# A change to a kernel

A Trainium2 kernel in raw Bass. Each change is traced through the code before it is run; then its result is given, and at the end why.

## The inputs

From the reference program:

~~~python
D_MODEL = 1024
BATCH = 1
SEQ = 256
DEPTH = 2
DEC_BATCH = 8
DEC_SEQ = 1
PAST_LEN = 1024
PAGE_SIZE = 128
N_POOL_LAYERS = (DEPTH + 1) // 2
N_NSA_LAYERS = DEPTH // 2
POOL_WINDOWS = (2, 4, 8, 16)
N_POOL_GROUPS = len(POOL_WINDOWS)
POOL_GROUP = D_MODEL // N_POOL_GROUPS
POOL_BUF = max(POOL_WINDOWS) - 1
N_HEADS = 16
HEAD_DIM = D_MODEL // N_HEADS
N_KV_HEADS = 4
GQA = N_HEADS // N_KV_HEADS
CMP_BLOCK = 32
SLC_BLOCK = 64
SLC_TOPK = 16
WINDOW = 512
Q_BLOCK = 64
N_BRANCH = 3
KV_W = N_KV_HEADS * HEAD_DIM
Q_W = N_HEADS * HEAD_DIM
NSA_IN_COLS = Q_W + 6 * KV_W + N_BRANCH * N_HEADS
FORCE_BONUS = 1000.0
D_FF = 3584
N_EXPERTS = 8
TOP_K = 2
EPS = 1e-6
NEG = -1e30
kernel_name = 'pool_nsa_hybrid_decode_step'
_drawn_inputs = setup_inputs
def setup_inputs(seed: int = 0) -> dict:
    key = jax.random.key(seed)
    k = jax.random.split(key, 24)
    f32 = jnp.float32
    n_pages = PAST_LEN // PAGE_SIZE
    n_used = DEC_BATCH * n_pages
    n_phys = n_used + n_used // 4
    win_buf = min(WINDOW, PAST_LEN)
    def nrm(kk, shape, s):
        return jax.random.normal(kk, shape, f32) * s
    page_table = jax.random.permutation(k[5], n_phys)[:n_used].astype(jnp.int32).reshape(DEC_BATCH, n_pages)
    return {
        'x_prompt': nrm(k[0], (BATCH, SEQ, D_MODEL), 1.0),
        'x_sample': nrm(k[1], (DEC_BATCH, DEC_SEQ, D_MODEL), 1.0),
        'state_pool': nrm(k[2], (N_POOL_LAYERS, DEC_BATCH, POOL_BUF, D_MODEL), 1.0),
        'cache_kv': nrm(k[3], (N_NSA_LAYERS, n_phys, PAGE_SIZE, 4, N_KV_HEADS, HEAD_DIM), 1.0),
        'state_win': nrm(k[4], (N_NSA_LAYERS, DEC_BATCH, win_buf, 2, N_KV_HEADS, HEAD_DIM), 1.0),
        'page_table': page_table,
        'norm_mix': 1.0 + nrm(k[6], (DEPTH, D_MODEL), 0.05),
        'w_pool': nrm(k[7], (N_POOL_LAYERS, N_POOL_GROUPS, POOL_GROUP, POOL_GROUP), POOL_GROUP ** -0.5),
        'pool_scale': 0.5 + nrm(k[8], (N_POOL_LAYERS, D_MODEL), 0.05),
        'w_nsa_in': nrm(k[9], (N_NSA_LAYERS, D_MODEL, NSA_IN_COLS), D_MODEL ** -0.5),
        'w_cmp_k': (1.0 + nrm(k[10], (N_NSA_LAYERS, CMP_BLOCK, N_KV_HEADS), 0.1)) / CMP_BLOCK,
        'w_cmp_v': (1.0 + nrm(k[11], (N_NSA_LAYERS, CMP_BLOCK, N_KV_HEADS), 0.1)) / CMP_BLOCK,
        'w_nsa_out': nrm(k[12], (N_NSA_LAYERS, Q_W, D_MODEL), Q_W ** -0.5),
        'norm_ffn': 1.0 + nrm(k[13], (DEPTH, D_MODEL), 0.05),
        'w_ffn_gate': nrm(k[14], (N_POOL_LAYERS, D_MODEL, D_FF), D_MODEL ** -0.5),
        'w_ffn_up': nrm(k[15], (N_POOL_LAYERS, D_MODEL, D_FF), D_MODEL ** -0.5),
        'w_ffn_down': nrm(k[16], (N_POOL_LAYERS, D_FF, D_MODEL), D_FF ** -0.5),
        'w_router': nrm(k[17], (N_NSA_LAYERS, D_MODEL, N_EXPERTS), D_MODEL ** -0.5),
        'w_moe_gate': nrm(k[18], (N_NSA_LAYERS, N_EXPERTS, D_MODEL, D_FF), D_MODEL ** -0.5),
        'w_moe_up': nrm(k[19], (N_NSA_LAYERS, N_EXPERTS, D_MODEL, D_FF), D_MODEL ** -0.5),
        'w_moe_down': nrm(k[20], (N_NSA_LAYERS, N_EXPERTS, D_FF, D_MODEL), D_FF ** -0.5),
        'norm_final': 1.0 + nrm(k[21], (D_MODEL,), 0.05),
    }
def setup_inputs(seed=0):
    import zlib
    import numpy as np
    out = dict(_drawn_inputs(seed))
    spreads = {}
    factors = {'w_cmp_k': 8.0, 'w_cmp_v': 6.163}
    for name, (base, spread) in spreads.items():
        noise = np.random.default_rng([zlib.crc32(name.encode()), seed]).standard_normal(out[name].shape)
        drawn = base * np.exp(spread * noise) if base else spread * noise
        out[name] = __import__('jax').numpy.asarray(drawn.astype(out[name].dtype))
    for name, factor in factors.items():
        out[name] = (out[name] * factor).astype(out[name].dtype)
    return out
~~~

## The kernel

This version passes the check below. Parts that the changes do not touch are left out, as marked.

~~~python
from contextlib import ExitStack
import numpy as np
import concourse.bass as bass
from concourse import mybir
F32 = mybir.dt.float32
I32 = mybir.dt.int32
U32 = mybir.dt.uint32
ALU = mybir.AluOpType
ACT = mybir.ActivationFunctionType
AX = mybir.AxisListType.X
P = 128
D = 1024
NC = D // P
TP = 256
TS = 8
# ... lines 16 to 20 left out
NH, NKV, GQA, HD = 16, 4, 4, 64
# ... lines 22 to 25 left out
NPAGE = PAST // PAGE
# ... lines 27 to 35 left out
NE = 8
FG = 512
NG = DFF // FG
FS = FG // P
NSLOT = 7
TILE = NC * FG
TT = T // 3
CT = 32
NT = 3
BAND0 = P + POOL_BUF + 1
BAND = BAND0 + P + 2 * TS
CAP = NT * CT
ITEM_TILES = (3, 2, 3, 3, 2, 3, 3, 2)
LT = ITEM_TILES[-1]
# ... lines 50 to 55 left out
LOOP0 = NE - 1
GATE, UP, DOWN = range(3)
NK = 8
EXPERT_TILES = 3 * NK
PART_AT = (0, 2048)
PART_W = (512, 384)
PART_R = (4, 3)
HW = sum(PART_W)
SLOPES = np.exp2(-8.0 * np.arange(1, NH + 1, dtype=np.float32) / NH).astype(np.float32)
def constants():
# ... lines 66 to 68 left out
    out["ident"] = np.eye(P)
# ... lines 70 to 111 left out
    before = np.zeros((P, TS))
    before[TS:] = np.repeat(np.eye(TS), POOL_BUF, axis=0) * np.tile(np.arange(POOL_BUF) >= POOL_BUF + 1 - w, TS)[:, None] / w
    return np.concatenate([full[:P, :BAND0], full[P:, P:], own, before], axis=1)
def const_columns():
    at, cols = 0, {}
    for name, a in constants().items():
        cols[name] = (at, a.shape[1])
        at += a.shape[1]
    return cols, at
class Steps:
    def __init__(self, eng, sem):
        self.eng, self.sem, self.n, self.per, self.it = eng, sem, 0, 0, None
    def __call__(self, ins):
        ins.then_inc(self.sem, 1)
        self.n += 1
    def settle(self):
        if self.it is None:
            self.eng.wait_ge(self.sem, self.n)
        else:
            self.eng.wait_ge(self.sem, self.it * self.per + self.n)
# ... lines 132 to 140 left out
def build(nc, x_prompt, x_sample, state_pool, cache_kv, state_win, page_table, norm_mix, w_pool, pool_scale,
# ... lines 142 to 146 left out
    with ctx:
        def sb(name, shape, dt=F32):
            return ctx.enter_context(nc.sbuf_tensor(name, shape, dt))
        def sem(name):
            return ctx.enter_context(nc.semaphore(name))
        mm = nc.tensor.matmul
        tr = nc.tensor.transpose
        Q_SLOT0 = (DENSE_TILES + 3) % NSLOT
        cols, n_const = const_columns()
        n_const -= 4 * BAND
        cst = sb("cst", [P, n_const])
        def K(name, rows=P):
            a, n = cols[name]
            return cst[0:rows, a:a + n]
        ident = K("ident")
# ... lines 162 to 179 left out
        banks = ctx.enter_context(nc.psum_tensor("banks", [P, 8, 512], F32))
        def carve(base, *sizes):
            out, at = [], 0
            for n in sizes:
                out.append(base[:, at:at + n])
                at += n
            assert at <= base.shape[1], (at, base.shape)
# ... lines 187 to 237 left out
        PT = [arena[:, at:at + 512] for at in (0, 512, 6 * T, 10 * T)]
# ... lines 239 to 252 left out
        msg = msg_f.rearrange("p (t n) -> p t n", t=NT)
        mh = mh_f.rearrange("p (t n) -> p t n", t=NT)
# ... lines 255 to 272 left out
        consts_in, vecs_in, xin, xsin, states_in, wpool_in, band_in, small_in, wcmp_in = (
            sem(n) for n in ("consts_in", "vecs_in", "xin", "xsin", "states_in", "wpool_in", "band_in", "small_in",
                             "wcmp_in"))
        tile_in = [sem(f"tile_in{s}") for s in range(NK)]
        kv_in = [sem(f"kv_in{k}") for k in range(12)]
        stage_in = [sem(f"stage_in{i}") for i in range(3)]
        stored, rows_moved = sem("stored"), sem("rows_moved")
        g_in, rows_ready = sem("g_in"), sem("rows_ready")
        xt_ps, xt_act, xt_dve, tok_sums, tok_root, vec_ps, vec_sb, wkT_ps, wkT_sb, wb_ready = (
            sem(n) for n in ("xt_ps", "xt_act", "xt_dve", "tok_sums", "tok_root", "vec_ps", "vec_sb", "wkT_ps", "wkT_sb",
                             "wb_ready"))
        sq_ready, sq_added, ms_ready, rms_ready, h_ready = (sem(n) for n in (
            "sq_ready", "sq_added", "ms_ready", "rms_ready", "h_ready"))
        band_ready, pool_ps, pool_act, pool_dve, mixed, pool_added = (sem(n) for n in ("band_ready", "pool_ps", "pool_act", "pool_dve", "mixed", "pool_added"))
        gu_ps, silu_done, hid_done, down_ps, ffn_added = (sem(n) for n in (
            "gu_ps", "silu_done", "hid_done", "down_ps", "ffn_added"))
        proj_ps, gate_scaled, proj_dve, nat_ps, nat_act, nat_dve, gates_ps, gate_e, gates_ready = (sem(n) for n in (
            "proj_ps", "gate_scaled", "proj_dve", "nat_ps", "nat_act", "nat_dve", "gates_ps", "gate_e", "gates_ready"))
        qz_zero, qz_ready, cp_ready, vcp_ps, vcp_sb, rep_ps, vcz_ready, cs_ps, cs_in, cs_exp, cs_w = (
            sem(n) for n in ("qz_zero", "qz_ready", "cp_ready", "vcp_ps", "vcp_sb", "rep_ps", "vcz_ready", "cs_ps",
                             "cs_in", "cs_exp", "cs_w"))
        kt_ps, kt_act, kt_dve, sc_done, comp_ps, comp_read, picked_all, xc_ps, kc_act, kc_dve, kc_used = (sem(n) for n in (
            "kt_ps", "kt_act", "kt_dve", "sc_done", "comp_ps", "comp_read", "picked_all", "xc_ps", "kc_act", "kc_dve", "kc_used"))
        dec_max, dec_exp, imp_in, imp_ps, gd_ps, dec_sum, dec_scaled, cr_sb, vd_ps = (sem(n) for n in (
            "dec_max", "dec_exp", "imp_in", "imp_ps", "gd_ps", "dec_sum", "dec_scaled", "cr_sb", "vd_ps"))
        ps_ps, ps_in, ps_max, ps_exp, pw_ready, pt_ps, pt_sb, pv_done, o_sb = (sem(n) for n in (
            "ps_ps", "ps_in", "ps_max", "ps_exp", "pw_ready", "pt_ps", "pt_sb", "pv_done", "o_sb"))
# ... lines 300 to 307 stand in the diff
        od_nat, odt_ps = sem("od_nat"), sem("odt_ps")
        xw_ready, rt_ps, xn_norm = sem("xw_ready"), sem("rt_ps"), sem("xn_norm")
        rows_sb, xg_in, xe_half = sem("rows_sb"), sem("xg_in"), sem("xe_half")
        ident_in = sem("ident_in")
        dve_steps, filled, wq_ready = sem("dve_steps"), sem("filled"), sem("wq_ready")
        KV_TILE0 = DENSE_TILES
        Q_TILE0 = KV_TILE0 + 3
        O_TILE0 = Q_TILE0 + 2
        assert O_TILE0 + 2 == USES_BEFORE * NSLOT
# ... lines 317 to 324 left out
        def wait_tile(eng, t):
            eng.wait_ge(tile_in[t % NSLOT], 16 * (t // NSLOT + 1) + (16 if t >= O_TILE0 else 0))
        def wait_expert_tile(eng, i, kind, k):
            old = 0 if k >= NSLOT else 16 * USES_BEFORE + extra(k)
            eng.wait_ge(tile_in[k], i * (16 * 3) + (old + 16 * (kind + 1)))
# ... lines 330 to 336 left out
        def expert_view(kind, k):
            if kind != DOWN:
                return ring_f[:, 4 * HW * k:4 * HW * (k + 1)]
            part, q = divmod(k, 4)
            n = PART_R[part] * D
            at = part * 4 * PART_R[0] * D + q * n
            return ring_f[:, at:at + n]
        def used(i, kind, k):
            return i * EXPERT_TILES + (kind * NK + k + 1)
        def tiles_before(i):
            if isinstance(i, int):
                return sum(ITEM_TILES[:i])
            return i * LT + (sum(ITEM_TILES[:LOOP0]) - LOOP0 * LT)
        def part_tiles_before(i):
# ... lines 351 to 363 stand in the diff
            return 16 * (TS if VALUE_CHUNK[k] < NPAGE else 1) + (part_value(k // 2) if k % 2 == 0 else 0)
        GCOL = QW + 6 * KVW
        w_in_v = w_nsa_in[0].rearrange("(c p) n -> p c n", p=P)
        block = ctx.enter_context(nc.Block())
        @block.sync
        def _(sp):
            sp.dma_start(cst[:, 0:2 * P], consts[:, 0:2 * P]).then_inc(ident_in, 16)
            sp.dma_start(x_nat, x_prompt[0].rearrange("(j p) d -> p j d", p=P)).then_inc(xin, 16)
            sp.dma_start(samp[0:TS, :], x_sample.rearrange("b q d -> (b q) d")).then_inc(xsin, 16)
# ... lines 373 to 380 left out
            def load_pages(b, half, dst, c0, c1, done):
                for n in range(4):
                    at = b * NPAGE + half * 4 + n
                    pid = sp.value_load(pages[0:1, at:at + 1], min_val=0, max_val=cache_kv.shape[1] - 1)
                    src = cache_kv[0, bass.ds(pid, 1)].rearrange("o t s k d -> (o t) (s k d)")
                    sp.dma_start(dst[:, n], src[:, c0:c1]).then_inc(done, 16)
# ... lines 387 to 395 left out
            def value_chunk(k):
                c = VALUE_CHUNK[k]
                dst = vchunk[k].rearrange("p (b n) -> p b n", b=TS)
                if c < NPAGE:
                    for b in range(TS):
                        at = b * NPAGE + c
                        pid = sp.value_load(pages[0:1, at:at + 1], min_val=0, max_val=cache_kv.shape[1] - 1)
                        src = cache_kv[0, bass.ds(pid, 1)].rearrange("o t s k d -> (o t) (s k d)")
                        sp.dma_start(dst[:, b], src[:, 3 * KVW:4 * KVW]).then_inc(kv_in[k], 16)
                else:
                    rows = slice(P * (c - NPAGE), P * (c - NPAGE + 1))
                    sp.dma_start(dst, state_win[0, :, rows, 1].rearrange("b p k d -> p b (k d)")).then_inc(kv_in[k], 16)
            def out_tile(n):
                t = O_TILE0 + n
                for k2 in range(2):
                    r0 = (2 * n + k2) * GQA * HD
                    sp.dma_start(slot_view(t % NSLOT, "down")[HD * k2:HD * (k2 + 1)],
                                 w_nsa_out[0, r0:r0 + GQA * HD].rearrange("(g d) n -> d g n", d=HD)
                                 ).then_inc(tile_in[t % NSLOT], 16)
            for t in range(DENSE_TILES + 5):
# ... lines 416 to 434 left out
                sp.dma_start(slot_view(s, shape), src).then_inc(tile_in[s], 16)
# ... lines 436 to 464 left out
                    sp.wait_ge(kt_ps, 8 * (k // 2 + 1))
                value_chunk(k)
            for n in range(2):
                sp.wait_ge(vd_ps, 2 * (n + 1))
                out_tile(n)
            def expert_tile(i, kind, k, weights):
                if kind == UP:
                    sp.wait_ge(tile_used, used(i, GATE, k))
                elif kind == DOWN:
# ... lines 474 to 480 stand in the diff
                        expert_tile(i, kind, k, weights)
            first = [w[0, 0] for w in (w_moe_gate, w_moe_up, w_moe_down)]
            for k in range(4):
                sp.wait_ge(vd_ps, 2 * (k + 3))
                expert_tile(0, GATE, k, first)
            sp.wait_ge(pt_ps, 32)
            expert_tile(0, GATE, 4, first)
            sp.wait_ge(wo_ps, NC)
            for k in range(5, NK):
                expert_tile(0, GATE, k, first)
            for kind in (UP, DOWN):
# ... lines 492 to 495 left out
            def chosen(i):
                return sp.value_load(items[0:1, i:i + 1] if isinstance(i, int) else items[0:1, bass.ds(i, 1)],
                                     min_val=0, max_val=NR * NE - 1)
            sp.wait_ge(table_ready, 1)
            for i in range(1, LOOP0):
# ... lines 501 to 503 left out
            with sp.Fori(LOOP0, count) as i:
# ... lines 505 to 515 left out
        def _(gp):
# ... lines 517 to 542 left out
            for j in range(2):
                rows = slice(j * P, (j + 1) * P)
                gp.dma_start(new_kv_prompt[0, 0, rows].rearrange("t s k d -> t (s k d)"), kvn[:, j, 0:4 * KVW]
                             ).then_inc(stored, 16)
                gp.dma_start(new_win_prompt[0, 0, rows].rearrange("t s k d -> t (s k d)"), kvn[:, j, 4 * KVW:]
# ... lines 548 to 561 left out
            def fetch_rows(i, nt):
                gp.wait_ge(rows_sb, i + 1)
                gp.wait_ge(xe_ps, i + 1)
                gp.indirect_dma_start(out=xg[0:CT * nt, :], out_offset=None, in_=h_rows,
                                      in_offset=bass.IndirectOffsetOnAxis(ap=rows_of[0:CT * nt, 0:1], axis=0)
                                      ).then_inc(xg_in, 16)
            gp.wait_ge(stored, 16 * 10)
            for i in range(LOOP0):
                fetch_rows(i, ITEM_TILES[i + 1])
            gp.wait_ge(xg_in, 16 * LOOP0)
            gp.dma_start(g_final[0:TT, :], bc(norm_final, 0, TT)).then_inc(xg_in, 16)
        @block.tensor
        def _(pe):
# ... lines 575 to 588 left out
            for c in range(NC):
                for j in range(2):
                    tr(banks[:, c, j * P:(j + 1) * P], x_nat[:, j, c * P:(c + 1) * P], ident)
                tr(banks[:, c, TP:T], samp[0:TS, c * P:(c + 1) * P], ident[0:TS, 0:TS]).then_inc(xt_ps, 1)
            pe.wait_ge(vecs_in, 6 * 16)
            pe.wait_ge(xt_dve, 1)
            tr(banks[:, 0, 0:48], vec_rows[:, :], ident[0:48, 0:48]).then_inc(vec_ps, 1)
            pe.wait_ge(band_ready, 1)
            for c in (1, 2, 3, 4, 5, 6, 7, 0):
# ... lines 598 to 603 left out
                mm(banks[:, c, 0:BAND0], x_nat[:, 0, c * P:(c + 1) * P], band[:, c // 2, 0:BAND0],
                   start=True, stop=False, skip_group_check=True)
            pe.wait_ge(band_ready, 3)
            pe.wait_ge(states_in, 16)
            def pool_chunk(c):
                mm(banks[:, c, P:TP], x_nat[:, 1, c * P:(c + 1) * P], band[:, c // 2, BAND0:BAND0 + P],
                   start=False, stop=False, skip_group_check=True)
                mm(banks[:, c, TP:T + TS], samp[:, c * P:(c + 1) * P], band[:, c // 2, BAND0 + P:],
                   start=False, stop=True, skip_group_check=True).then_inc(pool_ps, 1)
# ... lines 613 to 688 left out
            for n in range(N_PROJ):
# ... lines 690 to 696 left out
                if n == N_PROJ - 1:
                    pe.wait_ge(small_in, 3 * 16)
                    w, rows = w_gates[:, :, :], 48
                else:
# ... lines 701 to 703 left out
                    w, rows = slot_view(t % NSLOT, "up"), P
                for c in range(NC):
# ... lines 706 to 711 left out
                    else:
                        at = c * FG + (n - 12) % GQA * P
                        lhs = wq[(n - 12) // GQA][:, at:at + P]
                    last = mm(banks[0:rows, n % 4, 0:T], lhs, hT[:, c], start=(c == 0), stop=(c == NC - 1))
                last.then_inc(proj_ps, 1)
            pe.wait_ge(cp_ready, 3)
            for a in range(2):
                last = tr(banks[0:NCMP_P, 7, P * a:P * (a + 1)], vcp[:, a, :], ident)
            last.then_inc(vcp_ps, 1)
            pe.wait_ge(proj_dve, 12)
            for w in range(9):
                j, quad = divmod(w, 3)
                rows = P if j < 2 else TS
# ... lines 725 to 728 left out
                for c in range(4):
                    last = tr(banks[0:rows, 4 + w % 4, c * P:(c + 1) * P], zkv[:, 4 * quad + c, j * P:j * P + rows],
                              ident)
# ... lines 732 to 734 left out
            for j in range(3):
                rows = P if j < 2 else TS
                last = tr(banks[0:rows, 5, 48 * j:48 * (j + 1)], gz[0:48, j * P:j * P + rows], ident[0:48, 0:48])
# ... lines 738 to 740 left out
            for b in range(TS):
                last = tr(banks[:, b // 4, P * (b % 4):P * (b % 4 + 1)],
                          cmp_rows[:, 2 * b:2 * b + 2].rearrange("p m d -> p (m d)"), ident)
# ... lines 744 to 764 left out
            def compressed_scores():
                pe.wait_ge(kc_act, 4)
                pe.wait_ge(kc_dve, 4)
                for j in range(2):
                    for a in range(2):
                        for i in range(4):
                            b, rows = 2 * i + j, slice(32 * i, 32 * (i + 1))
                            last = mm(banks[rows, 3, 32:32 + NCMP_D], qz[:, a, b, rows], kcT[b // 4][:, b % 4, a],
                                      start=False, stop=(j == 1 and a == 1), skip_group_check=True)
                last.then_inc(kc_used, 1)
            def key_round(r):
# ... lines 776 to 778 left out
                for i in range(4):
                    if r:
                        pe.wait_ge(kt_dve if i % 2 else kt_act, 2 * (r - 1) + i // 2 + 1)
                    for c in range(4):
                        last = tr(banks[:, 4 + i, P * c:P * (c + 1)], kpart[p][:, i, c, P * a:P * (a + 1)], ident)
                    last.then_inc(kt_ps, 1)
            def score_round(r):
# ... lines 786 to 795 left out
                for i in range(4):
                    rows = slice(32 * i, 32 * (i + 1))
                    last = mm(banks[rows, piece, :], qz[:, a, 2 * i + j, rows], KT[:, r % 2, i], start=(j == 0 and a == 0),
                              stop=(j == 1 and a == 1), skip_group_check=True)
# ... lines 800 to 820 left out
            for i in range(2):
                last = tr(banks[:, 7, P * i:P * (i + 1)], pcp_f[:, P * i:P * (i + 1)], ident)
# ... lines 823 to 838 left out
            def prompt_transposes(pair):
                m, a, g, i = where(pair)
                for k2 in range(2):
# ... lines 842 to 845 left out
                    for r in range(2):
                        for t in range(i + 1):
                            at = (r * (i + 1) + t) * P
                            last = tr(banks[:, 2 + k2, at:at + P], PR[:, n % 8, r, t * P:(t + 1) * P], ident)
                    last.then_inc(pt_ps, 1)
            def prompt_values(pair):
                m, a, g, i = where(pair)
                if i == 0:
                    if m >= 2:
                        pe.wait_ge(o_sb, m - 1)
                    mm(banks[:, m % 2, 0:TP], vcz[:, m], pcT, start=True, stop=False, skip_group_check=True)
                pe.wait_ge(pt_sb, 2 * pair + 2)
                for r, kind in enumerate((VS_, VW_)):
                    for t in range(i + 1):
                        for k2 in range(2):
                            half = slice(HD * k2, HD * (k2 + 1))
                            at = (r * (i + 1) + t) * P
                            c0 = kind * KVW + (2 * a + k2) * HD
                            last = mm(banks[half, m % 2, i * P:(i + 1) * P], kvn[:, t, c0:c0 + HD],
                                      PT[(2 * pair + k2) % 4][:, at:at + P], start=False, stop=(r == 1 and t == i),
                                      skip_group_check=True)
                            if r == 1 and t == i:
                                last.then_inc(pv_done, 1)
            def compressed_value_rows():
                for b in range(TS):
                    x, z = divmod(b, 2)
                    for a in range(2):
                        last = mm(banks[32 * x:32 * (x + 1), 6, KVW * z + P * a:KVW * z + P * (a + 1)],
                                  vcT[b // 4][:, b % 4, a], ident, start=True, stop=True, skip_group_check=True)
                last.then_inc(pdt_ps, 1)
            def compressed_weight_columns():
                pe.wait_ge(imp_in, 1)
                for x in range(4):
                    last = mm(banks[32 * x:32 * (x + 1), 3, 0:32], sc_c, ident[:, 32 * x:32 * (x + 1)],
                              start=True, stop=True, skip_group_check=True)
                last.then_inc(pdt_ps, 1)
            def selected_weight_columns():
                pe.wait_ge(dec_scaled, 1)
                for c in range(8):
                    last = tr(banks[:, c // 4, (c % 4) * P:(c % 4 + 1) * P], sc_s[:, c * P:(c + 1) * P], ident)
                    if c % 4 == 3:
                        last.then_inc(pdt_ps, 1)
            def window_weight_columns():
                pe.wait_ge(dec_scaled, 2)
                for c in range(4):
                    last = tr(banks[:, 7, c * P:(c + 1) * P], sc_w[:, c * P:(c + 1) * P], ident)
                last.then_inc(pdt_ps, 1)
            def own_weight_columns():
                pe.wait_ge(pdt_sb, 6)
                for r in range(2):
                    last = tr(banks[0:TS, 7, P * r:P * (r + 1)], pn[:, r, :], ident)
                last.then_inc(pdt_ps, 1)
            def decode_values(k):
                outs = [banks[32 * x:32 * (x + 1), 6, :] for x in range(4)]
                cols = [slice(32 * x, 32 * (x + 1)) for x in range(4)]
                if k == 0:
                    pe.wait_ge(pdt_sb, 5)
                    for x in range(4):
                        mm(outs[x], PcT[cols[x], :], vcn[cols[x]], start=True, stop=False, skip_group_check=True)
                if k == VALUE_CHUNK.index(NPAGE):
                    pe.wait_ge(pdt_sb, 6)
                if k < 12:
# ... lines 908 to 910 left out
                    for x in range(4):
                        last = mm(outs[x], prob[:, cols[x]], vchunk[k][:, 512 * x:512 * (x + 1)], start=False, stop=False,
                                  skip_group_check=True)
                    last.then_inc(vd_ps, 1)
                else:
                    pe.wait_ge(pdt_sb, 7)
                    for r, kind in enumerate((VS_, VW_)):
                        for z in range(2):
                            for x in range(4):
                                last = mm(banks[cols[x], 6, KVW * z:KVW * (z + 1)], PnT[0:TS, r, cols[x]],
                                          kvs[0:TS, kind * KVW:(kind + 1) * KVW], start=False, stop=(r == 1),
                                          skip_group_check=True)
                    last.then_inc(vd_ps, 1)
            def decode_outputs():
                pe.wait_ge(od_nat, 1)
                for n in range(4):
                    last = tr(banks[:, 7, P * n:P * (n + 1)], odn[:, P * n:P * (n + 1)], ident)
# ... lines 928 to 952 left out
            def after_out(c):
# ... lines 954 to 956 left out
                for j in range(NTC):
                    last = mm(banks[0:TT, 7, NE * j:NE * (j + 1)], xw[:, c, j * TT:(j + 1) * TT], router[:, c, :],
                              start=(c == 0 and j == 0), stop=(c == NC - 1), skip_group_check=True)
# ... lines 960 to 968 left out
                for j in range(NTC):
                    last = tr(banks[0:TT, 1 + j, (c % 4) * P:(c % 4 + 1) * P], xw[:, c, j * TT:(j + 1) * TT], ident)
# ... lines 971 to 985 left out
            for j in range(NTC):
                last = tr(banks[0:TT, 0, j * P:(j + 1) * P], rms[:, j * TT:(j + 1) * TT], ident)
# ... lines 988 to 997 left out
            def gather(nt):
                cap = CT * nt
# ... lines 1000 to 1005 left out
                last.then_inc(xe_ps, 1)
            def rows_of_next(i):
                pe.wait_ge(P_ready, i + 2)
                for j in range(NTC):
                    for t in range(LT):
                        for hf in range(2):
                            q = 2 * hf + t
                            last = mm(banks[CT * q:CT * (q + 1), 4, :], Pm[0:TT, j, CT * t:CT * (t + 1)],
                                      xn[0:TT, j, 512 * hf:512 * (hf + 1)], start=(j == 0), stop=(j == NTC - 1),
                                      skip_group_check=True)
                last.then_inc(xe_ps, 1)
            def turn_next(i):
                pe.wait_ge(rows_sb, i * 1 + 1)
                for b in range(4):
                    last = tr(banks[:, 5, P * b:P * (b + 1)], xg[:, P * b:P * (b + 1)], ident)
                last.then_inc(xe_ps, 1)
            def turn_rows(i, nt):
                cap = CT * nt
                pe.wait_ge(xg_in, i * 16 + 16)
                for c in range(NC):
                    last = tr(banks[:, 4 + c // 4, (c % 4) * cap:(c % 4 + 1) * cap],
                              xg[0:cap, c * P:(c + 1) * P], ident[0:cap, 0:cap])
                last.then_inc(xe_ps, 1)
            keep_clock(2, 4)
            pe.wait_ge(xn_act, 5)
            pe.wait_ge(xn_dve, 1)
            pe.wait_ge(P_ready, 1)
            gather(ITEM_TILES[0])
            mm(banks[:, 5, 0:P], ones, ident, start=True, stop=True).then_inc(so_ps, NC)
            def products(kind, c, t, w):
                for part in range(2):
                    for q in range(4):
                        at = PART_AT[part] + PART_W[part] * q
# ... lines 1039 to 1055 stand in the diff
                    if c == 0 and not first:
                        pe.wait_ge(xe_sb, i * 2 + 2)
                    wait_expert_tile(pe, i, GATE, c)
                    for t in range(nt):
                        last = products(GATE, c, t, expert_view(GATE, c))
                        if c == NC - 1 and t < nt - 1:
                            last.then_inc(mgu_ps, 1)
                    last.then_inc(tile_used, 1)
                    if not first:
                        scatter(i - 1, before, c)
            def up_stage(i, first, nt, after):
                for c in range(NC):
                    wait_expert_tile(pe, i, UP, c)
                    for t in range(nt):
                        if c == 0:
                            pe.wait_ge(msilu, tiles_before(i) + (t + 1))
# ... lines 1072 to 1079 stand in the diff
                            pe.wait_ge(so_added, i * NC + NC)
                        pe.wait_ge(G_ready, i + 1)
                        if isinstance(i, int):
                            pe.wait_ge(P_ready, i + 2)
                            for j in range(NTC):
                                last = mm(banks[0:CT * after, 6, 400:401], Pm[0:TT, j, 0:CT * after],
                                          K("token", TT)[:, j:j + 1], start=(j == 0), stop=(j == NTC - 1))
                        for j in range(NTC):
                            last = mm(banks[0:CT * nt, 7, j * TT:(j + 1) * TT], Gm[0:TT, j, 0:CT * nt], ident[0:TT, 0:TT],
                                      start=True, stop=True)
                        last.then_inc(gt_ps, 1)
                    if c == 3 and not isinstance(i, int):
                        rows_of_next(i)
            def down_products(k, nt, places):
                part, q4 = divmod(k, 4)
                w = expert_view(DOWN, k).rearrange("p (r n) -> p r n", n=D)
                for r in range(PART_R[part]):
# ... lines 1097 to 1123 stand in the diff
                        turn_rows(i, after)
                    if k == 3 and not isinstance(i, int):
                        turn_next(i)
                    if not isinstance(i, int) and k < 6:
                        if k == 5:
                            pe.wait_ge(xe_sb, i * 2 + 4)
                        rows_of_x(k)
            def scatter(i, nt, c):
                if c == 0:
                    pe.wait_ge(gt_sb, i + 1 if isinstance(i, int) else i * 2 + (2 - LOOP0))
                    pe.wait_ge(yn_sb, i + 1 if isinstance(i, int) else i * 2 + (2 - LOOP0))
                if c >= 2:
                    pe.wait_ge(so_added, i * NC + (NC + c - 1))
                for q in range(4):
                    at = c * P + CT * q
                    last = mm(banks[CT * q:CT * (q + 1), 6 + c % 2, 0:T], ynat[0:CT * nt, at:at + CT], GT[0:CT * nt, :],
                              start=True, stop=True, skip_group_check=True)
                last.then_inc(so_ps, 1)
            def rows_of_x(w):
                j, hf = divmod(w, 2)
                for c in range(4):
                    mm(banks[0:TT, w, c * P:(c + 1) * P], xT[:, 4 * hf + c, j * TT:(j + 1) * TT], ident,
                       start=(c == 0), stop=(c == 3), skip_group_check=True)
# ... lines 1147 to 1150 left out
            for i in range(LOOP0):
                item(i, i == 0, ITEM_TILES[i], ITEM_TILES[i - 1], ITEM_TILES[i + 1])
            pe.wait_ge(table_ready, 1)
            count = pe.value_load(n_items[0:1, 0:1], min_val=NE, max_val=MAXI)
            with pe.Fori(LOOP0, count) as i:
                item(i, False, LT, NT, LT)
                keep_clock(1, 7)
                pe.wait_ge(gt_sb, i * 2 + (2 - LOOP0))
                pe.wait_ge(yn_sb, i * 2 + (1 - LOOP0))
            for j in range(NTC):
                mm(banks[0:TT, 2 * j, :], GT[0:64, j * TT:(j + 1) * TT], ynat[0:64, 0:512],
                   start=False, stop=True, skip_group_check=True).then_inc(yt_ps, 1)
                mm(banks[0:TT, 2 * j + 1, :], GT2[64:P, j * TT:(j + 1) * TT], ynat[64:P, 512:1024],
                   start=False, stop=True, skip_group_check=True).then_inc(yt_ps, 1)
        @block.scalar
        def _(act):
# ... lines 1167 to 1187 left out
            for c in range(5, NC):
                act.wait_ge(xt_ps, c + 1)
                nc.scalar.copy(xT[:, c], banks[:, c, 0:T]).then_inc(xt_act, 1)
# ... lines 1191 to 1205 left out
            for w in range(0, 9, 2):
                act.wait_ge(nat_ps, w + 1)
                j, quad = divmod(w, 3)
                dst = kvn[:, j, 512 * quad:512 * (quad + 1)] if j < 2 else kvs[0:TS, 512 * quad:512 * (quad + 1)]
                nc.scalar.copy(dst, banks[0:(P if j < 2 else TS), 4 + w % 4, :]).then_inc(nat_act, 1)
# ... lines 1211 to 1214 left out
            for dst, x in ((kcT[0], 0), (vcT[0], 1)):
                for hf in range(2):
                    v = banks[HD * hf:HD * (hf + 1), 0, :].rearrange("p (b n s a k) -> p b a n s k", b=4, n=16, s=2, a=2)
                    for k2 in range(2):
                        nc.scalar.copy(dst[HD * k2:HD * (k2 + 1), :, :, 16 * hf:16 * (hf + 1)], v[:, :, :, :, x, k2]
                                       ).then_inc(kc_act, 1)
            for r in range(ROUNDS):
                for i in (0, 2):
# ... lines 1223 to 1225 left out
                    nc.scalar.copy(KT[:, r % 2, i], banks[:, 4 + i, :]).then_inc(kt_act, 1)
                if r == 0:
                    act.wait_ge(cs_ps, 1)
                    nc.scalar.copy(pc_turned, banks[:, 1, :]).then_inc(cr_sb, 1)
# ... lines 1230 to 1239 left out
            nc.scalar.copy(pcT, banks[:, 7, 0:TP]).then_inc(pdt_sb, 1)
            act.wait_ge(pdt_ps, 2)
            nc.scalar.copy(vcn, banks[:, 6, :].rearrange("p (z n) -> p z n", z=2)).then_inc(pdt_sb, 1)
            act.wait_ge(pdt_ps, 3)
            nc.scalar.copy(PcT, banks[:, 3, 0:32]).then_inc(pdt_sb, 1)
            for q in range(2):
                act.wait_ge(pdt_ps, q + 4)
                nc.scalar.copy(hT[:, 2 + 2 * q:4 + 2 * q, 0:2 * P], banks[:, q, :].rearrange("p (m n) -> p m n", m=2)
# ... lines 1248 to 1250 left out
            for p in range(18):
# ... lines 1252 to 1259 left out
                if p >= 2:
                    width = 2 * P * (p % 2 + 1)
                    for q in (2 * p - 4, 2 * p - 3):
# ... lines 1263 to 1265 left out
                        nc.scalar.copy(PT[q % 4][:, 0:width], banks[:, 2 + q % 2, 0:width]).then_inc(pt_sb, 1)
                if p == 3:
                    act.wait_ge(pdt_ps, 6)
                    nc.scalar.copy(PwT_f, banks[:, 7, :]).then_inc(pdt_sb, 1)
                if p == 5:
                    act.wait_ge(pdt_ps, 7)
                    nc.scalar.copy(PnT_f[0:TS, :], banks[0:TS, 7, 0:2 * P]).then_inc(pdt_sb, 1)
                if p == 14:
                    act.wait_ge(vd_ps, 13)
                    nc.scalar.copy(odn, banks[:, 6, :]).then_inc(od_nat, 1)
            def rows_out(hf, j):
                nc.scalar.copy(xn[0:TT, j, 512 * hf:512 * (hf + 1)], banks[0:TT, 1 + j, :]).then_inc(xn_act, 1)
# ... lines 1278 to 1291 left out
            def xe_copies(nt, first=False):
                cap = CT * nt
                for hf in range(2):
                    if first:
                        act.wait_ge(xe_ps if hf else xe_half, 1)
                    nc.scalar.copy(xe[:, 4 * hf:4 * hf + 4, 0:cap],
                                   banks[:, 4 + (3 if first else 1) * hf, 0:4 * cap].rearrange("p (c s) -> p c s", c=4)).then_inc(xe_sb, 1)
            xe_copies(ITEM_TILES[0], True)
            def item(i, nt, after):
                for t in range(nt):
                    if t < nt - 1:
                        act.wait_ge(mgu_ps, part_tiles_before(i) + (t + 1))
                    else:
                        act.wait_ge(tile_used, used(i, GATE, NK - 1))
                    for part in range(2):
                        a = PART_W[0] * part
                        last = fn(msg[:, t, a:a + PART_W[part]], banks[:, 2 * t + part, 0:PART_W[part]], ACT.Silu)
                    last.then_inc(msilu, 1)
                if not isinstance(i, int):
                    fn(y_rms[0:TT, 0:1], eps[0:TT, 0:1], ACT.Sqrt)
                if isinstance(i, int):
                    act.wait_ge(gt_ps, i + 1)
                    act.wait_ge(xg_in, i * 16)
                    nc.scalar.copy(rows_of[0:CT * after, :], banks[0:CT * after, 6, 400:401]).then_inc(rows_sb, 1)
# ... lines 1316 to 1327 stand in the diff
                else:
                    act.wait_ge(xe_ps, i * 2 + (LOOP0 + 3 - 2 * LOOP0))
                    turned = banks[:, 5, :].rearrange("p (c h s) -> p c h s", c=4, h=2)
                    for hf in range(2):
                        nc.scalar.copy(xe[:, 4 * hf:4 * hf + 4, 0:CT * LT], turned[:, :, hf]).then_inc(xe_sb, 1)
                act.wait_ge(tile_used, i * EXPERT_TILES + EXPERT_TILES)
                for hf in range(2):
                    if hf and not isinstance(i, int):
                        act.wait_ge(gt_sb, i * 2 + (2 - LOOP0))
                    last = nc.scalar.copy(ynat[0:64, 512 * hf:512 * (hf + 1)], banks[64 * hf:64 * (hf + 1), 6, :])
                    if hf == 0 and not isinstance(i, int):
                        last.then_inc(yn_sb, 1)
                if nt == 3:
                    for h in range(4):
                        q = (h + 2) % 4
                        last = nc.scalar.copy(ynat[64:96, 256 * h:256 * (h + 1)], banks[CT * q:CT * (q + 1), 7, 0:256])
                last.then_inc(yn_sb, 1)
            for i in range(LOOP0):
                item(i, ITEM_TILES[i], ITEM_TILES[i + 1])
            act.wait_ge(table_ready, 1)
            count = act.value_load(n_items[0:1, 0:1], min_val=NE, max_val=MAXI)
            with act.Fori(LOOP0, count) as i:
                item(i, LT, LT)
# ... lines 1351 to 1358 left out
        def _(dve):
# ... lines 1360 to 1460 left out
            def order_queries(q):
                wait_tile(dve, Q_TILE0 + q)
                src = slot_view(Q_SLOT0 + q, "up").rearrange("p c (k g d) -> p c k g d", k=2, g=GQA)
                dst = wq[q].rearrange("p (c g k d) -> p c g k d", c=NC, g=GQA, k=2)
                if q:
                    dve.wait_ge(wq_ready, 2)
                for k2 in range(2):
                    V.tensor_copy(dst[:, :, :, k2, :], src[:, :, k2]).then_inc(wq_ready, 1)
            dve.wait_ge(qz_zero, 3)
            def compress_prompt():
                dve.wait_ge(proj_dve, 4)
                for s, kind in enumerate((KC_, VC_)):
                    for a in range(2):
                        at = (2 * s + a) * TP
                        step(tt(sc_s[:, at:at + TP].rearrange("p (n c) -> p n c", n=NCMP_P),
# ... lines 1476 to 1501 left out
            for w in range(1, 9, 2):
                dve.wait_ge(nat_ps, w + 1)
                j, quad = divmod(w, 3)
                dst = kvn[:, j, 512 * quad:512 * (quad + 1)] if j < 2 else kvs[0:TS, 512 * quad:512 * (quad + 1)]
                V.tensor_copy(dst, banks[0:(P if j < 2 else TS), 4 + w % 4, :]).then_inc(nat_dve, 1)
            dve.wait_ge(proj_dve, 20)
            qz0 = 12 * T + 8 * T
            for a in range(2):
                for k2 in range(2):
                    at = qz0 + a * TS * P + (2 * a + k2) * GQA
                    base = arena[HD * k2:HD * (k2 + 1), at:at + GQA]
                    dst = bass.AP(base.tensor, base.offset, [list(base.ap[0]), [P + NH, TS], [1, GQA]])
                    step(V.tensor_copy(dst, qT[HD * k2:HD * (k2 + 1), a, :, TP:T].rearrange("p g b -> p b g")))
# ... lines 1515 to 1558 left out
            def compressed_columns():
                dve.wait_ge(xc_ps, 2)
                for dst, x in ((kcT[1], 0), (vcT[1], 1)):
                    for hf in range(2):
                        v = banks[HD * hf:HD * (hf + 1), 1, :].rearrange("p (b n s a k) -> p b a n s k", b=4, n=16, s=2, a=2)
                        for k2 in range(2):
                            V.tensor_copy(dst[HD * k2:HD * (k2 + 1), :, :, 16 * hf:16 * (hf + 1)], v[:, :, :, :, x, k2]
# ... lines 1566 to 1776 left out
            def places(code, nt):
                cap = CT * nt
                for j in range(NTC):
                    last = ts(Pm[R, j, 0:cap], K("iota_s", TT)[:, 0:cap], posc[R, j, bass.ds(code, 1)], None, ALU.is_equal)
                last.then_inc(P_ready, 1)
            for j in range(NTC):
                last = ts(Pm[R, j, 0:CT * ITEM_TILES[0]], K("iota_s", TT)[:, 0:CT * ITEM_TILES[0]], posc[R, j, 0:1], rs3[R, j:j + 1],
                          ALU.is_equal, ALU.mult)
            last.then_inc(P_ready, 1)
# ... lines 1786 to 1825 left out
            def code_of(i):
                return dve.value_load(items[0:1, i:i + 1] if isinstance(i, int) else items[0:1, bass.ds(i, 1)],
                                      min_val=0, max_val=NR * NE - 1)
            def weighted_places(code, nt):
                cap = CT * nt
# ... lines 1831 to 1833 left out
                last.then_inc(G_ready, 1)
            dve.wait_ge(xe_ps, 1)
# ... lines 1836 to 1839 left out
                    dve.wait_ge(so_ps, i * NC + (NC + c + 1))
                    tt(xT[:, c], banks[:, 6 + c % 2, 0:T], xT[:, c], ALU.add).then_inc(so_added, 1)
            def item(i, first, nt, after):
                if not first:
                    scattered(i - 1)
                weighted_places(code_of(i), nt)
                places(code_of(i + 1), after)
                dve.wait_ge(gt_ps, i + 1)
                if not isinstance(i, int):
# ... lines 1849 to 1865 stand in the diff
            for i in range(LOOP0):
                item(i, i == 0, ITEM_TILES[i], ITEM_TILES[i + 1] if i + 1 < LOOP0 else LT)
            count = dve.value_load(n_items[0:1, 0:1], min_val=NE, max_val=MAXI)
            with dve.Fori(LOOP0, count) as i:
                item(i, False, LT, LT)
            dve.wait_ge(xg_in, 16 * (LOOP0 + 1))
            for j in range(NTC):
                dve.wait_ge(rms_ready, 4 + j)
                step(V.reciprocal(y_rstd[R, j:j + 1], y_rms[R, j:j + 1]))
# ... lines 1875 to 1899 left out
~~~

## The check

Each version is built for the chip and then run in the instruction-level simulator with its race detector on. The run must end, and the outputs must be finite and agree with the reference within bounds. A version can fail by a data race, a semaphore race, a deadlock, NaN or inf, wrong values, a read of memory that it has not written, or a refusal by the build. The simulator fills memory that was never written with NaN and refuses most reads of bytes that still belong to an earlier tile.

## Change 1, to the kernel above

~~~diff
--- before.py
+++ after.py
@@ -300,8 +300,8 @@
         pdt_ps, pdt_sb, od_sb, wo_ps, wo_added = (sem(n) for n in ("pdt_ps", "pdt_sb", "od_sb", "wo_ps", "wo_added"))
         xn_ps, xn_act, xn_dve, lg_ps, top_gap, top_exp, sel_ready, pos_ps, table_ready = (sem(n) for n in (
             "xn_ps", "xn_act", "xn_dve", "lg_ps", "top_gap", "top_exp", "sel_ready", "pos_ps", "table_ready"))
-        P_ready, G_ready, xe_ps, xe_sb, tile_used, mgu_ps, msilu, mhid, mt_ps, mt_sb = (sem(n) for n in (
-            "P_ready", "G_ready", "xe_ps", "xe_sb", "tile_used", "mgu_ps", "msilu", "mhid", "mt_ps", "mt_sb"))
+        P_ready, G_ready, xe_ps, xe_sb, tile_used, mgu_ps, msilu, mhid, mt_sb = (sem(n) for n in (
+            "P_ready", "G_ready", "xe_ps", "xe_sb", "tile_used", "mgu_ps", "msilu", "mhid", "mt_sb"))
         gt_ps, gt_sb, yn_sb, so_ps, so_added, yt_ps, y_ready, y_stored = (sem(n) for n in (
             "gt_ps", "gt_sb", "yn_sb", "so_ps", "so_added", "yt_ps", "y_ready",
             "y_stored"))
@@ -351,13 +351,17 @@
             if isinstance(i, int):
                 return 2 * sum(n - 1 for n in ITEM_TILES[:i])
             return i * (2 * (LT - 1)) + 2 * (sum(n - 1 for n in ITEM_TILES[:LOOP0]) - LOOP0 * (LT - 1))
+        def turned_before(i):
+            if isinstance(i, int):
+                return 2 * sum(ITEM_TILES[:i])
+            return i * (2 * LT) + 2 * (sum(ITEM_TILES[:LOOP0]) - LOOP0 * LT)
         def moe_source(weights, kind, k):
             w = weights[kind]
             if kind != DOWN:
                 return w.rearrange("(c p) f -> p c f", p=P)[:, k]
             part, q = divmod(k, 4)
             rows = w[PART_AT[part]:PART_AT[part] + 4 * PART_W[part]]
-            return rows.rearrange("(q p r) n -> p q (r n)", q=4, r=PART_R[part])[:, q]
+            return rows.rearrange("(s j f r) n -> j s f (r n)", s=4, j=4, r=PART_R[part])[q]
         def part_value(p):
             return 16 * (16 if p < 4 else 4)
         def chunk_value(k):
@@ -474,7 +478,10 @@
                     sp.wait_ge(tile_used, used(i, UP, min(k + 1, NK - 1)))
                 elif not isinstance(i, int) or i > 0:
                     sp.wait_ge(tile_used, (i - 1) * EXPERT_TILES + (DOWN * NK + k + 1))
-                sp.dma_start(expert_view(kind, k), moe_source(weights, kind, k)).then_inc(tile_in[k], 16)
+                dst = expert_view(kind, k)
+                if kind == DOWN:
+                    dst = dst.rearrange("(s f) n -> s f n", s=4)
+                sp.dma_start(dst, moe_source(weights, kind, k)).then_inc(tile_in[k], 16)
             def expert(i, weights):
                 for kind in range(3):
                     for k in range(NK):
@@ -1039,17 +1046,9 @@
                         last = mm(banks[CT * q:CT * (q + 1), 2 * t + part, 0:PART_W[part]], xe[:, c, CT * t:CT * (t + 1)],
                                   w[:, at:at + PART_W[part]], start=(c == 0), stop=(c == NC - 1), skip_group_check=True)
                 return last
-            def turn_hidden(i, t):
-                pe.wait_ge(mhid, tiles_before(i) + (t + 1))
-                for part in range(2):
-                    for r in range(PART_R[part]):
-                        a = PART_W[0] * part
-                        last = tr(banks[:, 2 * t + part, P * r:P * (r + 1)],
-                                  msg[:, t, a + r:a + PART_W[part]:PART_R[part]], ident)
-                last.then_inc(mt_ps, 1)
             def gate_stage(i, first, nt, before):
                 if not first:
-                    pe.wait_ge(mt_sb, tiles_before(i))
+                    pe.wait_ge(mt_sb, turned_before(i))
                 for c in range(NC):
                     if first and c % 4 == 0:
                         pe.wait_ge(xe_sb, c // 4 + 1)
@@ -1072,8 +1071,6 @@
                         last = products(UP, c, t, expert_view(UP, c))
                         if c == NC - 1 and t < nt - 1:
                             last.then_inc(mgu_ps, 1)
-                        if c == NC - 1 and t == 1 and nt == 3:
-                            turn_hidden(i, 0)
                     last.then_inc(tile_used, 1)
                     if c == 2:
                         if not first:
@@ -1097,27 +1094,26 @@
                     for n in range(4 * places[0], 4 * places[1]):
                         place, q = divmod(n, 4)
                         t, h = (q % 2, 2 * (q // 2) + place) if place < 2 else (2, (q + 2) % 4)
-                        at = PART_W[0] * part + P * r + CT * q4
+                        at = PART_W[0] * part + CT * (PART_R[part] * q4 + r)
                         last = mm(banks[CT * q:CT * (q + 1), 6 + place // 2, 256 * (place % 2):256 * (place % 2 + 1)],
                                   mh[:, t, at:at + CT], w[:, r, 256 * h:256 * (h + 1)],
                                   start=(k == 0 and r == 0 and place != 1), stop=(k == NK - 1 and r == PART_R[1] - 1),
                                   skip_group_check=True)
                 return last
             def down_stage(i, nt, after):
-                for t in range(nt):
-                    if t or nt == 2:
-                        turn_hidden(i, t)
                 if isinstance(i, int):
                     pe.wait_ge(rows_sb, i + 1)
                 pe.wait_ge(gt_sb, i + 1 if isinstance(i, int) else i * 2 + (1 - LOOP0))
-                pe.wait_ge(mt_sb, tiles_before(i) + 2)
+                pe.wait_ge(mt_sb, turned_before(i) + 2)
                 for k in range(NK):
                     wait_expert_tile(pe, i, DOWN, k)
                     if k == 0 and nt == 3:
                         down_products(k, nt, (0, 2))
-                        pe.wait_ge(mt_sb, tiles_before(i) + 3)
+                        pe.wait_ge(mt_sb, turned_before(i) + 3)
                         last = down_products(k, nt, (2, 3))
                     else:
+                        if k == 4:
+                            pe.wait_ge(mt_sb, turned_before(i) + 2 * nt)
                         last = down_products(k, nt, (0, nt))
                     last.then_inc(tile_used, 1)
                     if k == 3 and isinstance(i, int):
@@ -1316,12 +1312,6 @@
                 else:
                     act.wait_ge(xe_ps, i * 2 + (LOOP0 + 2 - 2 * LOOP0))
                     nc.scalar.copy(xg[:, 0:512], banks[:, 4, :]).then_inc(rows_sb, 1)
-                for t in range(nt):
-                    act.wait_ge(mt_ps, tiles_before(i) + (t + 1))
-                    for part in range(2):
-                        a = PART_W[0] * part
-                        last = nc.scalar.copy(mh[:, t, a:a + PART_W[part]], banks[:, 2 * t + part, 0:PART_W[part]])
-                    last.then_inc(mt_sb, 1)
                 if isinstance(i, int):
                     act.wait_ge(xe_ps, i + 2)
                     xe_copies(after)
@@ -1849,17 +1839,26 @@
                     V.memset(GT[CT * LT:CAP, :], 0.0)
                     V.tensor_copy(GT2[64:P, :], banks[0:64, 7, 0:T])
                 V.tensor_copy(GT[0:CT * nt, :], banks[0:CT * nt, 7, 0:T]).then_inc(gt_sb, 1)
+                def hidden(t, part):
+                    a, w = PART_W[0] * part, PART_W[part]
+                    tt(msg[:, t, a:a + w], msg[:, t, a:a + w], banks[:, 2 * t + part, 0:w], ALU.mult).then_inc(mhid, 1)
+                def turn(t, part, n):
+                    a, w = PART_W[0] * part, PART_W[part]
+                    dve.wait_ge(mhid, turned_before(i) + n)
+                    V.transpose(mh[:, t, a:a + w].rearrange("p (j r s) -> p j r s", j=4, s=CT),
+                                msg[:, t, a:a + w].rearrange("p (j f r) -> p j r f", j=4, f=CT)).then_inc(mt_sb, 1)
                 for t in range(nt):
                     dve.wait_ge(msilu, tiles_before(i) + (t + 1))
                     if t < nt - 1:
                         dve.wait_ge(mgu_ps, part_tiles_before(i) + (nt + t))
                     else:
                         dve.wait_ge(tile_used, used(i, UP, NK - 1))
-                    for part in range(2):
-                        a = PART_W[0] * part
-                        last = tt(msg[:, t, a:a + PART_W[part]], msg[:, t, a:a + PART_W[part]],
-                                  banks[:, 2 * t + part, 0:PART_W[part]], ALU.mult)
-                    last.then_inc(mhid, 1)
+                    hidden(t, 0)
+                    turn(t, 0, t + 1)
+                for t in range(nt):
+                    hidden(t, 1)
+                for t in range(nt):
+                    turn(t, 1, nt + t + 1)
                 if not isinstance(i, int):
                     dve.wait_ge(tile_used, i * EXPERT_TILES + EXPERT_TILES)
                     V.tensor_copy(ynat[64:P, 512:1024], banks[64:P, 6, :]).then_inc(gt_sb, 1)
~~~

### Trace

**Step 1. Hunks in order.**
- Semaphores: `mt_ps` is dropped; `mhid` and `mt_sb` stay.
- `turned_before` is added (two counts per tile). `moe_source` regroups DOWN rows as `(s j f r)`.
- `expert_tile`: the DOWN destination becomes a view `[4, 32, n]`.
- PE: `turn_hidden` is removed. `gate_stage` waits on `turned_before(i)`.
- `up_stage`: the early turn of tile 0 goes.
- `down_products`: the `mh` offset changes. `down_stage`: turns go, and the `mt_sb` waits become +2, +3, and `2 * nt` at `k == 4`.
- ACT: the copies from banks 0 to 5 into `mh` go, with their `mt_ps` waits.
- DVE: `hidden(t, part)` reads bank `2 * t + part`; `turn` writes `mh` from `msg` and raises `mt_sb`.

**Step 2. Does the new layout agree with the weights?** The gate and up products put slice q of a part on partitions 32q to 32q+31, so `msg` at partition 32q+s, column `j*32*R + f*R + r`, is token s and feature `PART_W*q + j*32*R + f*R + r`. A 32×32 block transpose over `(j, r)` moves it to partition 32q+f, column `32*(R*j + r) + s`. The weight row for s=q is `q*4*32*R + j*32*R + f*R + r`, with 4·32·4 = 512 and 4·32·3 = 384, equal to `PART_W`. The matmul's `at = PART_W[0]*part + CT*(R*q4 + r)` picks j=q4. The arithmetic is consistent.

**Step 3. Counts.** For i=0, nt=3, `mhid` rises to 1, 2, 3 with a turn after each, then 4, 5, 6, and the turns wait 4, 5, 6. Item 1 starts at 6 = 2·3. At i=7 the formula gives 7·4 + 2·(19−14) = 38 = 2·19. Each count is met by DVE instructions already issued, so no turn waits on something later.

**Step 4. Do the removed waits leave `msg`, `mh` or `xe` exposed?** ACT's next Silu into `msg` follows the next gate products, and the gate begins with `pe.wait_ge(mt_sb, turned_before(i))`, so all turns of the previous item are done. The next item's turn into `mh` waits on `msilu`, hence on gate matmuls that follow the down matmuls; matmuls complete in program order. `xe_copies` still waits on `xe_ps`, raised in the down stage after the up products have read `xe`. These three hold.

**Step 5. DOWN destination view.** `dst.rearrange("(s f) n -> s f n", s=4)` has a leading step of 32 partitions and a second dimension stepping one partition. The Trainium skill's DMA page says a non-leading SBUF dimension that steps whole partitions builds, runs and mis-addresses on the chip. Here the two dimensions are uniform and could be folded to 128 partitions, but no printed line folds them, and the source strides of s and f do not fold. Whether the simulator follows the flat reading or the chip's is not shown, so this remains a live risk of wrong values or a refusal.

**Step 6. New operands.** `hidden` has one PSUM input and one SBUF input, legal for VectorE. `turn` is SBUF to SBUF, with partitions from dimension 0 and 32-element inner runs. The skill allows 32×32 blocks; the strided 4-D form is not discussed. The dtypes of `msg_f` and `mh_f` are in omitted lines.

**Step 7. Who now protects banks 0 to 5 after the up stage?** Formerly PE waited for `mhid` before turning a tile, and ACT's copies of both parts preceded `mt_sb`. So +3 meant that all six banks had been read. Now `mt_sb` +3 means only that turns (0,0), (1,0) and (2,0) are done. DVE's later order is `hidden(0,1)`, `hidden(1,1)`, `hidden(2,1)`, reading banks 1, 3 and 5. Only the `k == 4` wait covers them. Does PE write one of those banks before k=4?

**Step 8. Item 0, nt=3, after=2.** At k=0 PE waits for `mt_sb` 2, then 3. It runs k=1, 2, 3, and then `if k == 3 and isinstance(i, int):` calls `turn_rows(0, 2)`. That writes `banks[:, 4 + c // 4, ...]`: bank 4 for c=0..3, and bank 5, columns 0 to 255, for c=4..7. `hidden(2, 1)` reads `banks[:, 5, 0:384]` on all partitions. The wait to 6 comes only in the next trip, k=4.

**Step 9. Does another wait close it?** `turn_rows` waits on `xg_in` 16. That DMA waits on `rows_sb` and `xe_ps`; `rows_sb` comes from ACT after `gt_ps`, which PE raised during the up stage, and ACT's Silus. `wait_expert_tile` follows SP loads, which wait on PE's `tile_used`. `gt_sb` precedes every `hidden` on DVE. None follows `hidden(2, 1)`. PE's write to bank 5 and DVE's read of the same columns are unordered: a data race, and a possible same-bank collision too. Items with nt=2 use banks 0 to 3 only, so their `turn_rows` is harmless.

**Step 10. Dynamic loop.** `rows_of_x(k)` writes bank k after trip k. Bank 0 is covered by +2, but bank 1 after k=1 and bank 3 after k=3 precede the `k == 4` wait, while `hidden(0,1)` and `hidden(1,1)` may still read them. This is the same fault a second time.

**Step 11. Weighing.** The missing order on bank 5 is present already in item 0, and no schedule supplies an edge; DVE is likely to be early in time, yet order is what the detector checks. The DOWN view of step 5 or the strided transpose could provoke a build refusal first, and mis-addressing would show as wrong values only later. The expected failure is a data race between `turn_rows` on PE and `hidden(2, 1)` on DVE.

Verdict before the run: it fails with a data race (chance of passing: 9 in 100).

### Result

The version was refused by the build.

~~~text
AssertionError: Cannot rearrange SBTensorHandle or PSumTensorHandle across different partitions
  line 1896, in kernel: build(nc, *args)
  line 372, in build: @block.sync
  line 500, in _: expert_tile(0, kind, k, first)
  line 483, in expert_tile: dst = dst.rearrange("(s f) n -> s f n", s=4)
~~~

## Trying a fix

Step 5 named this line as a risk: line 483 splits 128 SBUF partitions into 4 and 32. Feature order `(f j r)` makes the source partition step uniform, so no split is needed. Steps 8 to 10 found the race behind it; the full `mt_sb` wait must precede those bank writes.

~~~diff
--- before.py
+++ after.py
@@ -362,5 +362,5 @@
             part, q = divmod(k, 4)
             rows = w[PART_AT[part]:PART_AT[part] + 4 * PART_W[part]]
-            return rows.rearrange("(s j f r) n -> j s f (r n)", s=4, j=4, r=PART_R[part])[q]
+            return rows.rearrange("(p q r) n -> p q (r n)", q=4, r=PART_R[part])[:, q]
         def part_value(p):
             return 16 * (16 if p < 4 else 4)
@@ -479,8 +479,5 @@
                 elif not isinstance(i, int) or i > 0:
                     sp.wait_ge(tile_used, (i - 1) * EXPERT_TILES + (DOWN * NK + k + 1))
-                dst = expert_view(kind, k)
-                if kind == DOWN:
-                    dst = dst.rearrange("(s f) n -> s f n", s=4)
-                sp.dma_start(dst, moe_source(weights, kind, k)).then_inc(tile_in[k], 16)
+                sp.dma_start(expert_view(kind, k), moe_source(weights, kind, k)).then_inc(tile_in[k], 16)
             def expert(i, weights):
                 for kind in range(3):
@@ -1113,5 +1110,5 @@
                         last = down_products(k, nt, (2, 3))
                     else:
-                        if k == 4:
+                        if k == 1:
                             pe.wait_ge(mt_sb, turned_before(i) + 2 * nt)
                         last = down_products(k, nt, (0, nt))
@@ -1846,6 +1843,6 @@
                     a, w = PART_W[0] * part, PART_W[part]
                     dve.wait_ge(mhid, turned_before(i) + n)
-                    V.transpose(mh[:, t, a:a + w].rearrange("p (j r s) -> p j r s", j=4, s=CT),
-                                msg[:, t, a:a + w].rearrange("p (j f r) -> p j r f", j=4, f=CT)).then_inc(mt_sb, 1)
+                    V.transpose(mh[:, t, a:a + w].rearrange("p (b s) -> p b s", s=CT),
+                                msg[:, t, a:a + w].rearrange("p (f b) -> p b f", f=CT)).then_inc(mt_sb, 1)
                 for t in range(nt):
                     dve.wait_ge(msilu, tiles_before(i) + (t + 1))
~~~

Weight row `PART_W*s + 4*R*f + R*j + r` is linear in partition 32s+f, since `PART_W` is 32*4*R, so the plain 128-partition view serves and `tile_in` counts stay. Block b = R*j+r still lands where `at` reads it. The wait at k=1 orders every `hidden` before `rows_of_x(1)` and `turn_rows`, and DVE's turns need nothing later from PE. The strided 3-D transpose is the remaining risk of refusal or wrong values. Chance of passing: 66 in 100.

The patched version passed the check.

The run confirms that an unsplit `expert_view` with a uniform row step builds and that the regrouped `V.transpose` gives right values; the patched version was not run on a chip. The patch cures the refusal. The race repair was never tested alone. The wait at `k == 1` gives up overlap: the turns of part 1 must now end before the down products of k=1, while integer items with `nt == 3` need it only before `turn_rows`, and those with `nt == 2` only at `k == 4`.

## Why change 1 failed

`expert_view` returns an SBUF slice whose first dimension is the partitions, and `rearrange` may not split that dimension. The rule is the builder's own assertion. It agrees with the Trainium skill's SBUF and DMA pages, by which partitions come from dimension 0 alone. The warning in step 5, of a pattern that builds, runs and mis-addresses, concerns one that reaches the DMA; here `rearrange` refuses first. Before the change the DMA used `expert_view` unsplit and blocked the rows on the DRAM side.

On a chip. The build refuses this version, so no program exists and nothing reaches a chip.

The trace in hindsight. Step 5 quoted the right line but left it as "a live risk of wrong values or a refusal", noting that "no printed line folds them". It treated the view as an access pattern that would reach the DMA, and did not ask whether `rearrange` may split an SBUF handle's partition dimension at all. Step 11 then ranked the race first, although a build refusal precedes any run.

The race of steps 7 to 10 was not run in this version. By the code it stands: `turn_rows` after k=3 writes bank 5 while `hidden(2, 1)` may still read it, and the loop's `rows_of_x` writes banks 1 and 3 likewise. In the patched version the wait for `2 * nt` is at `k == 1`, ahead of all three writes.

To carry over. When a change calls `rearrange` on an SBUF or PSUM handle, as source or destination, check whether the pattern splits the partition dimension. If it does, expect this builder to refuse it; for a DMA between DRAM and SBUF, look for the blocking on the DRAM side instead.
